# A change to a kernel

A Trainium2 kernel in Tile. Each change is traced through the code before it is run; then its result is given, and at the end why.

## The inputs

From the reference program:

~~~python
D_MODEL = 1024
BATCH = 1
SEQ = 256
DEPTH = 2
CHUNK = 64
MEM_LEN = 256
Q_BLOCK = 128
N_MIXERS = 2
DA_HEADS = 6
DA_HEAD_DIM = 64
DA_WIDTH = DA_HEADS * 2 * DA_HEAD_DIM
HG_HEADS = 6
HG_KEY_DIM = 128
HG_VAL_DIM = 128
HG_KEY_WIDTH = HG_HEADS * HG_KEY_DIM
HG_VAL_WIDTH = HG_HEADS * HG_VAL_DIM
MEM_HEADS = 4
MEM_HEAD_DIM = 64
MEM_WIDTH = MEM_HEADS * MEM_HEAD_DIM
MIX_WIDTH = DA_WIDTH + MEM_WIDTH
D_FF_DENSE = 2816
N_EXPERTS = 8
TOP_K = 2
D_FF_EXPERT = 3584
EPS = 1e-6
MASK_VALUE = -1e30
N_A = (DEPTH + 1) // 2
N_B = DEPTH // 2
F32 = jnp.float32
RET_HEADS = 4
RET_DK = 256
RET_DV = 512
RET_CHUNK = 128
MLA_HEADS = 8
MLA_NOPE = 128
MLA_ROPE = 64
MLA_V = 128
MLA_Q_RANK = 256
MLA_KV_RANK = 256
ATTN_Q_BLOCK = 128
MOBA_HEADS = 16
MOBA_DH = D_MODEL // MOBA_HEADS
MOBA_BLOCK = 256
MOBA_TOPK = 3
MOBA_Q_CHUNK = 32
ROPE_THETA = 10000.0
LN_EPS = 1e-5
RMS_EPS = 1e-6
NEG = -1e30
DN_ALPHA = (2.0 * DEPTH) ** 0.25
DN_BETA = (8.0 * DEPTH) ** -0.25
N_ODD = DEPTH // 2
def setup_inputs(seed=0):
    out = dict(first_inputs(seed))
    for name, value in second_inputs(seed + 1).items():
        if name != "x":
            out[name + "_2"] = value
    for name, value in third_inputs(seed + 2).items():
        if name != "x":
            out[name + "_3"] = value
    return out
def setup_inputs(seed=0):
    import zlib
    import numpy as np
    out = dict(_drawn_inputs(seed))
    spreads = {}
    factors = {'a_mem_norm': 8.0,
     'b_out_norm': 3.324,
     'b_mem_norm': 8.0,
     'q_norm_even_2': 8.0,
     'kv_norm_even_2': 8.0,
     'norm_post_3': 2.958,
     'mlstm_conv_b_3': 2.692}
    for name, (base, spread) in spreads.items():
        noise = np.random.default_rng([zlib.crc32(name.encode()), seed]).standard_normal(out[name].shape)
        drawn = base * np.exp(spread * noise) if base else spread * noise
        out[name] = __import__('jax').numpy.asarray(drawn.astype(out[name].dtype))
    for name, factor in factors.items():
        out[name] = (out[name] * factor).astype(out[name].dtype)
    return out
~~~

## The kernel

This version passes the check below. Parts that the changes do not touch are left out, as marked.

~~~python
import math
from contextlib import ExitStack
import numpy as np
import concourse.bass as bass
import concourse.tile as tile
from concourse import mybir
from concourse._compat import with_exitstack
F32 = mybir.dt.float32
FR = mybir.dt.float32r
BF = mybir.dt.bfloat16
I32 = mybir.dt.int32
U32 = mybir.dt.uint32
U8 = mybir.dt.uint8
AF = mybir.ActivationFunctionType
ALU = mybir.AluOpType
AX = mybir.AxisListType
MUL, ADD, SUB, MAX, MIN = ALU.mult, ALU.add, ALU.subtract, ALU.max, ALU.min
P = 128
S = 256
D = 1024
NEG = -1e30
def f32(a):
    return np.ascontiguousarray(a, dtype=np.float32)
def constants():
# ... lines 25 to 33 left out
    for h in (64, 32, 16, 8, 4, 2, 1):
# ... lines 35 to 37 left out
        second = (i % (2 * h)) >= h
        lo = np.where(second, ref, i)[None, :]
        hi = np.where(second, i, ref)[None, :]
        lev.append((s_ > lo) & (s_ <= hi))
        sel.append(((seg[:, None] == seg[None, :]) & ~second[:, None])[:, second])
    sel.append(np.eye(P) > 0)
    suffix = i[:, None] > i[None, :]
    prefix = i[:, None] <= i[None, :]
# ... lines 46 to 69 left out
class Kern:
    def __init__(self, ctx, tc, ins, cst, out):
# ... lines 72 to 74 left out
        self.V, self.A, self.G, self.T = nc.vector, nc.scalar, nc.gpsimd, nc.tensor
        self.n = 0
        mk = lambda name, bufs, **k: ctx.enter_context(tc.tile_pool(name=name, bufs=bufs, **k))
        self.cp = mk("cp", 1)
        self.xp = mk("xp", 1)
        self.wp = mk("wp", 1)
        self.kp = mk("kp", 1)
# ... lines 82 to 84 left out
        self.NRAW, self.NHI, self.NLO, self.NK, self.NW = 3, 3, 3, 4, 5
        self.XM = 1
        self.x = self.xp.tile([P, 2, D], F32, name="x")
        self.added, self.turn, self.ahead, self.only, self.cut, self.held = (None, 0), 0, [], False, 2, None
        self.later, self.pace, self.spreading = [], 0, False
        self.setup()
    def spread(self, n):
        if not self.spreading:
            self.spreading = True
            for _ in range(min(n, len(self.later))):
                self.later.pop(0)()
            self.spreading = False
    def nm(self, s="t"):
        self.n += 1
        return f"{s}{self.n}"
    def small(self, n, dtype=F32, tag=None):
        return self.sm.tile([P, n], dtype, name=self.nm("s"), tag=tag or f"s{n}", bufs=6)
    def w2(self, shape=(P, 512), dtype=F32, tag="w2", bufs=None):
        return self.tp.tile(list(shape), dtype, name=self.nm("w"), tag=tag, bufs=bufs or self.NW)
    def bank(self, tag, shape=(P, 512), dtype=F32):
        return self.ps.tile(list(shape), dtype, name=self.nm("p"), tag="mm" if tag == "mm" else "q", bufs=4)
    def load(self, dst, src, eng=None):
        (eng or self.nc.sync).dma_start(dst, src)
    def const(self, name, pool=None, shape=None, dtype=F32):
        t = (pool or self.cp).tile(list(shape or self.c[name].shape), dtype, name=self.nm("c"))
        self.load(t, self.c[name])
        return t
    def bcast(self, src, n, pool, eng=None):
        t = pool.tile([P, n], F32, name=self.nm("b"))
        self.load(t, bass.AP(tensor=src.tensor, offset=src.offset, ap=[[0, P], [1, n]]), eng)
        return t
    def setup(self):
        self.ident = self.const("ident")
        self.gains = {}
        self.mem = self.load_mem()
    def load_mem(self):
        mem = self.big("kl", (P, 2, D))
        for m in range(2):
            self.load(mem[:, m], self.i["mem"][0, m * P:(m + 1) * P, :])
        return mem
    def columns(self, specs, pool=None):
# ... lines 126 to 128 left out
        for key, ap, n in specs:
            if rows + n > P:
                groups.append(cur)
                cur, rows = [], 0
            cur.append((key, ap, n, rows))
            rows += n
        groups.append(cur)
        for g in groups:
            tot = g[-1][3] + g[-1][2]
# ... lines 138 to 142 left out
            t = pool.tile([P, tot], F32, name=self.nm("g"))
            self.V.tensor_copy(t, pt[:, :tot])
            for key, ap, n, at in g:
                self.gains[key] = t[:, at:at + n]
    def rsq(self, v, scale=1.0, eps=0.0, mk=None):
        V = self.V
        n = v.shape[1]
        h, y, t = (mk() if mk else self.small(n, tag=f"r{n}") for _ in range(3))
        V.tensor_scalar(y, v, float(scale), float(eps), op0=MUL, op1=ADD)
        V.tensor_scalar(h, v, -0.5 * scale, -0.5 * eps, op0=MUL, op1=ADD)
        V.tensor_scalar(y.bitcast(I32), y.bitcast(I32), 1, None, op0=ALU.arith_shift_right)
        V.tensor_scalar(y.bitcast(I32), y.bitcast(I32), -1.0, float(0x5F3759DF), op0=MUL, op1=ADD)
        for _ in range(3):
            if n == 1:
                V.scalar_tensor_tensor(t, y, y, h, op0=MUL, op1=MUL)
            else:
                V.tensor_tensor(t, y, y, MUL)
                V.tensor_tensor(t, t, h, MUL)
            V.scalar_tensor_tensor(y, t, 1.5, y, op0=ADD, op1=MUL)
        return y
    def sumsq(self, x, w):
        ss = self.small(2)
        for m in range(2):
            junk = self.w2((P, w), BF)
            self.A.activation(junk, x[:, m, :w], AF.Square, accum_out=ss[:, m:m + 1])
        return ss
    def ktile(self):
        a = self.kp.tile([P, 8, S], FR, name=self.nm("kh"), tag="kh", bufs=self.NK)
        b = self.kp.tile([P, 8, S], FR, name=self.nm("kl"), tag="kl", bufs=self.NK)
        return a, b
    def big(self, which, shape, dtype=F32):
        return self.kp.tile(list(shape), dtype, name=self.nm("big"), tag=which, bufs=self.NK)
    def to_k(self, src, nk, kt, k0=0, gain=None, bias=None, scale=1.0):
        hi, lo = kt
        step = 1 if gain is not None else 2
        for k in range(0, nk, step):
            kk = min(step, nk - k)
            pt = self.bank("tp")
            pv = pt.rearrange("p (k t) -> p k t", t=S)
            for j in range(kk):
                for m in range(2):
                    self.T.transpose(pv[:, j, m * P:(m + 1) * P], src[:, m, (k + j) * P:(k + j + 1) * P], self.ident)
            h, l = hi[:, k0 + k:k0 + k + kk], lo[:, k0 + k:k0 + k + kk]
            if bias is not None:
                f = self.w2((P, S), tag="w1", bufs=2)
                if k % 2:
                    self.A.activation(f, pv[:, 0], AF.Identity, scale=gain[:, k:k + 1], bias=bias[:, k:k + 1])
                else:
                    self.V.tensor_scalar(f, pv[:, 0], gain[:, k:k + 1], bias[:, k:k + 1], op0=MUL, op1=ADD)
                self.A.activation(h[:, 0], f, AF.Copy)
                self.V.tensor_tensor(l[:, 0], f, h[:, 0].bitcast(F32), SUB)
            elif gain is not None:
                g = gain[:, k:k + 1]
                self.A.activation(h[:, 0], pv[:, 0], AF.Copy, scale=g)
                self.V.scalar_tensor_tensor(l[:, 0], pv[:, 0], g, h[:, 0].bitcast(F32), op0=MUL, op1=SUB)
            elif scale != 1.0:
                self.A.activation(h, pv[:, :kk], AF.Copy, scale=scale)
                self.V.scalar_tensor_tensor(l, pv[:, :kk], scale, h.bitcast(F32), op0=MUL, op1=SUB)
            else:
                self.A.activation(h, pv[:, :kk], AF.Copy)
                self.V.tensor_tensor(l, pv[:, :kk], h.bitcast(F32), SUB)
    def slot(self):
        pool, n = self.added
        self.turn = (self.turn + 1) % (self.NRAW + n)
        if self.turn < n or self.only:
            return pool.tile([P, 2048], F32, name=self.nm("raw"), tag="raw", bufs=n)
        return self.wp.tile([P, 2048], F32, name=self.nm("raw"), tag="raw", bufs=self.NRAW)
    def plain(self, parts, nk, w, slot=None):
        raw = slot if slot is not None else self.slot()
        rv = raw[:, :nk * w].rearrange("p (k c) -> p k c", k=nk)
        at = 0
        for ap in parts:
            wi = ap.shape[1]
            self.load(rv[:, :, at:at + wi], ap.rearrange("(k p) c -> p k c", p=P))
            at += wi
        return raw
    def hold(self, src, skip=1, n=3):
        one = self.small(1)
        self.V.tensor_copy(one, src)
        self.V.memset(one, 1.0)
        self.held = (one, skip, n)
    def weights(self, parts, nk, w):
        n = nk * w
        raw = (self.ahead.pop(0) if self.ahead else self.plain(parts, nk, w))[:, :n]
        hi = self.wp.tile([P, 2048], FR, name=self.nm("whi"), tag="whi", bufs=self.NHI)[:, :n]
        lo = self.wp.tile([P, 2048], FR, name=self.nm("wlo"), tag="wlo", bufs=self.NLO)[:, :n]
        c = n // self.cut
        for a in range(0, n, c):
            self.A.activation(hi[:, a:a + c], raw[:, a:a + c], AF.Copy)
        for a in range(0, n, c):
            r, h, l = raw[:, a:a + c], hi[:, a:a + c].bitcast(F32), lo[:, a:a + c]
            if self.held and self.held[1] <= 0:
                self.V.scalar_tensor_tensor(l, r, self.held[0], h, op0=MUL, op1=SUB)
            else:
                self.V.tensor_tensor(l, r, h, SUB)
        if self.held:
            t, skip, n = self.held
            self.held = (t, skip - 1, n - 1) if n > 1 else None
        self.spread(self.pace)
        return hi.rearrange("p (k c) -> p k c", k=nk), lo.rearrange("p (k c) -> p k c", k=nk)
    def linear(self, kts, nkt, parts, w, ms=((0, P), (P, P)), bias=None, k_first=0):
        out = [self.bank("mm") for _ in ms]
        step = max(1, min(nkt, 2048 // w))
        for k0 in range(0, nkt, step):
            nk = min(step, nkt - k0)
            wh, wl = self.weights([ap[k0 * P:(k0 + nk) * P, :] for ap in parts], nk, w)
            for o, (a, n) in zip(out, ms):
                for k in range(nk):
                    kh, kl = kts[(k0 + k) // 8]
                    kk = (k0 + k) % 8
                    first, last = k0 + k == 0, k0 + k == nkt - 1 and bias is None
                    self.T.matmul(o[:n, :w], kh[:, kk, a:a + n], wh[:, k], start=first, stop=False)
                    self.T.matmul(o[:n, :w], kh[:, kk, a:a + n], wl[:, k], start=False, stop=False)
                    self.T.matmul(o[:n, :w], kl[:, kk, a:a + n], wh[:, k], start=False, stop=last)
        if bias is not None:
            for o, (a, n) in zip(out, ms):
                self.T.matmul(o[:n, :w], self.ones2[:, :n], bias, start=False, stop=True)
        return out
    def linear_fm(self, kt, ap):
        wh, wl = self.weights([ap], 8, S)
        o = self.bank("mm", (P, 2, S))
        for b in range(2):
            sl = slice(b * P, (b + 1) * P)
            for k in range(8):
                self.T.matmul(o[:, b], wh[:, k, sl], kt[0][:, k], start=(k == 0), stop=False)
                self.T.matmul(o[:, b], wh[:, k, sl], kt[1][:, k], start=False, stop=False)
                self.T.matmul(o[:, b], wl[:, k, sl], kt[0][:, k], start=False, stop=(k == 7))
        return o
    def split_bias(self, wait):
        b = self.w2((120, 124))
        hi = self.w2((120, 124), FR, tag="w1", bufs=2)
        self.V.tensor_copy(b[:, 0:1], wait[:120, 0:1])
        self.load(b, self.i["b_in_3"][0].rearrange("(r c) -> r c", r=120))
        self.V.tensor_copy(hi, b)
        self.V.tensor_tensor(b, b, hi.bitcast(F32), SUB)
        dp = self.ctx.enter_context(self.tc.tile_pool(name="dp", bufs=1, space=bass.MemoryType.DRAM))
        self.brow = dp.tile([2, 14880], F32, name="brow")
        self.load(self.brow[0].rearrange("(r c) -> r c", r=120), hi.bitcast(F32))
        self.load(self.brow[1].rearrange("(r c) -> r c", r=120), b)
    def bias_rows(self, cols):
        r = self.p3.tile([2, 512], FR, name=self.nm("br"), tag="br", bufs=2)
        at = 0
        for c, w in cols:
            self.load(r[:, at:at + w].bitcast(F32), self.brow[:, c:c + w])
            at += w
        return r[:, :at]
    def project(self, kts, chunks, W, done):
        T = self.T
        out = {(m, n): self.bank("mm") for n in range(2) for m in range(2)}
        for k0, nk in chunks:
# ... lines 293 to 305 left out
    def residual(self, kts, chunks, W):
        def done(m, n, o):
            xs = self.x[:, m, n * 512:(n + 1) * 512]
            self.V.tensor_tensor(xs, xs, o, ADD)
        self.project(kts, chunks, W, done)
    def softmax_rows(self, s, G, p, sums):
        nb = self.small(G)
        self.V.tensor_reduce(nb, s, AX.X, MAX, negate=True)
        for g in range(G):
            self.A.activation(p[:, g], s[:, g], AF.Exp, bias=nb[:, g:g + 1], accum_out=sums[:, g:g + 1])
    def causal(self, m, heads, po, dv, sums):
        nk = P * (m + 1)
        G = 512 // nk
        T = self.T
# ... lines 320 to 355 left out
    def transposed(self, blocks, eng=None, bufs=None, tag="w2"):
        pt = self.bank("tp", (P, 4, P))
        for j, b in enumerate(blocks):
            self.T.transpose(pt[:, j], b, self.ident)
        t = self.w2((P, 4, P), tag=tag, bufs=bufs)
        n = len(blocks)
        if eng == "A":
            self.A.activation(t[:, :n], pt[:, :n], AF.Copy)
        else:
            self.V.tensor_copy(t[:, :n], pt[:, :n])
        return t
    def mem_side(self, pool, gain, W):
# ... lines 368 to 371 left out
        self.to_k(mem, 8, mk, gain=self.gains[gain])
        o = self.linear([mk], 8, [W], 512)
        kk = self.w2((P, 2, S))
        v = pool.tile([P, 2, S], F32, name=self.nm("mv"))
# ... lines 376 to 378 left out
        kT = pool.tile([P, 2, S], F32, name=self.nm("mkT"))
        self.fm(kk, 2, kT)
        return kT, v
    def fm(self, src, nb, dst, scale=None, offs=None):
        offs = offs or [b * P for b in range(nb)]
        for b0 in range(0, nb, 2):
# ... lines 385 to 394 left out
    def block1_mix_a(self):
        I, V, A, T, tc = self.i, self.V, self.A, self.T, self.tc
        with tc.tile_pool(name=self.nm("pa"), bufs=1) as pool:
            W = I["a_w_in"][0]
# ... lines 399 to 403 left out
            lv = pool.tile([P, 4, 64], F32, name="lamv")
# ... lines 405 to 412 left out
            neglam = pool.tile([P, 1], F32, name="neglam")
# ... lines 414 to 424 left out
            qm = pool.tile([P, 2, S], F32, name=self.nm("qm"))
            for m in range(2):
                A.activation(qm[:, m], o[m][:, :S], AF.Copy, scale=rq[:, m:m + 1])
            qmT = pool.tile([P, 2, S], F32, name=self.nm("qmT"))
            self.fm(qm, 2, qmT)
            om = pool.tile([P, 2, S], F32, name=self.nm("om"))
            self.mem_attention(kT_m, v_m, qmT, om, 0)
            self.to_k(om, 2, ck, 6)
            for g in range(3):
                cat = pool.tile([P, 2, S], F32, name=self.nm("cat"), tag="cat", bufs=1)
                qk = [pool.tile([P, 2, S], F32, name=self.nm("qk"), tag=f"qk{j}", bufs=1) for j in range(2)]
                qkT = [pool.tile([P, 2, S], F32, name=self.nm("qkT"), tag=f"qkT{j}", bufs=2) for j in range(2)]
                v = pool.tile([P, 2, S], F32, name=self.nm("v"), tag="v", bufs=2)
# ... lines 438 to 484 left out
    def head_rms(self, po, H, r0, gain, dst, gate=None):
        V, A = self.V, self.A
# ... lines 487 to 499 left out
    def block1_dense(self):
        I, V, A = self.i, self.V, self.A
        W, Wd = I["dense_w_gate_up"][0], I["dense_w_down"][0]
        F = 2816
        xk = self.ktile()
        self.to_k(self.x, 8, xk, gain=self.gains["dense_norm"])
        rstd = self.rsq(self.sumsq(self.x, D), 1.0 / D, 1e-6)
        hk = [self.ktile() for _ in range(3)]
        with self.tc.tile_pool(name=self.nm("pd"), bufs=1) as pool:
# ... lines 509 to 516 left out
    def swiglu(self, kts, W, F, rstd, hk, ms):
        V, A, T = self.V, self.A, self.T
# ... lines 519 to 542 left out
    def block1_mix_b(self):
        I, V, A, T, G, tc = self.i, self.V, self.A, self.T, self.G, self.tc
        with tc.tile_pool(name=self.nm("pb"), bufs=1) as pool:
            W = I["b_w_in"][0]
# ... lines 547 to 552 left out
            levsel = pool.tile([P, 7 * 64 + P], U8, name="levsel")
# ... lines 554 to 574 left out
            qm = pool.tile([P, 2, S], F32, name=self.nm("qm"), tag="q")
# ... lines 576 to 583 left out
            fl = pool.tile([P, 2, 768], FR, name="fl")
            A.activation(fh, fz, AF.Copy)
            V.tensor_tensor(fl, fz, fh.bitcast(F32), SUB)
            qmT = pool.tile([P, 2, S], F32, name=self.nm("qmT"), tag="qT", bufs=2)
            self.fm(qm, 2, qmT)
            om = pool.tile([P, 2, S], F32, name=self.nm("om"), tag="cat")
            self.mem_attention(kT_m, v_m, qmT, om, 0)
            self.to_k(om, 2, ck, 6)
            for g in range(3):
                c0 = S * g
                q = pool.tile([P, 2, S], F32, name=self.nm("q"), tag="q", bufs=1)
                v = pool.tile([P, 2, S], F32, name=self.nm("v"), tag="v", bufs=2)
                gt = pool.tile([P, 2, S], F32, name=self.nm("gt"), tag="gt", bufs=1)
# ... lines 597 to 608 left out
                qT = pool.tile([P, 2, S], F32, name=self.nm("qT"), tag="qT", bufs=2)
                kT = pool.tile([P, 2, S], F32, name=self.nm("kT"), tag="kT", bufs=2)
                self.fm(q, 2, qT)
                self.fm(kk[:, :, c0:c0 + S], 2, kT)
                cat = pool.tile([P, 2, S], F32, name=self.nm("cat"), tag="cat", bufs=1)
                ats = []
                for h in range(2):
                    at = pool.tile([P, 3, P], F32, name=self.nm("at"), tag="at", bufs=2)
# ... lines 617 to 619 left out
                    for half in range(2):
                        e = pool.tile([P, 2, 4, P], F32, name=self.nm("e"), tag="e", bufs=2)
# ... lines 622 to 662 left out
    def moe(self):
        I, V, A, T, G, tc = self.i, self.V, self.A, self.T, self.G, self.tc
        E, F = 8, 3584
        with tc.tile_pool(name=self.nm("pe"), bufs=1) as pool:
            tri = self.const("tri", pool)
            iota = self.const("iota", pool)
            rt = pool.tile([P, 8, E], F32, name="router")
# ... lines 670 to 698 left out
            sel = pool.tile([P, 2, E], F32, name="sel")
            cmb = pool.tile([P, 2, E], F32, name="cmb")
            lg, mx, fx, o1, o2 = (pool.tile([P, 2, E], F32, name=f"route{j}") for j in range(5))
            ix = pool.tile([P, 2, 8], U32, name="ix")
# ... lines 703 to 711 left out
            rk = pool.tile([P, 2, E], F32, name="rank")
# ... lines 713 to 723 left out
            th, tl = (pool.tile([P, 2, D], FR, name=self.nm("t")) for _ in range(2))
# ... lines 725 to 739 left out
            W = I["moe_w_gate_up"][0, 0]
            ahead = [self.plain([W[k * P:(k + 4) * P, c:c + 512]], 4, 512,
                                self.wp.tile([P, 2048], F32, name=self.nm("raw"), tag="raw", bufs=self.NRAW))
# ... lines 743 to 752 left out
    def gather(self, e, base, out):
        V, A, T = self.V, self.A, self.T
        pool, th, tl, sel, cmb, rk, iota = self.moe_state
        def places():
            g = pool.tile([P, 2, 2, P], FR, name=self.nm("g"), tag="g", bufs=2)
            for m in range(2):
                for j in range(2):
                    V.tensor_scalar(g[:, m, j], iota[:, base:base + P], rk[:, m, e + j:e + j + 1], sel[:, m, e + j:e + j + 1],
                                    op0=ALU.is_equal, op1=MUL)
            out["g"], out["x"] = g, self.ktile()
        def columns(k):
            g, (hi, lo) = out["g"], out["x"]
            pt = self.bank("tp", (P, 2, S))
            for j, t in enumerate((th, tl)):
                for m in range(2):
                    T.matmul(pt[:, j], t[:, m, k * P:(k + 1) * P], g[:, m].rearrange("p a b -> p (a b)"),
                             start=(m == 0), stop=(m == 1))
            A.activation(hi[:, k], pt[:, 0], AF.Copy)
            V.tensor_copy(lo[:, k], pt[:, 1])
        def back(j):
# ... lines 773 to 776 left out
            gT = pool.tile([P, 2, P], FR, name=self.nm("gT"), tag="gT", bufs=4)
# ... lines 778 to 781 left out
            w = pool.tile([P, 1], F32, name=self.nm("ws"), tag="ws", bufs=4)
# ... lines 783 to 785 left out
    def expert_slots(self, base):
        I, V, A, T, G = self.i, self.V, self.A, self.T, self.G
        E, F = 8, 3584
        got = {}
# ... lines 790 to 809 left out
                def scatter(m, n=n, yh=yh, yl=yl, gT=gT):
                    o = self.bank("tp")
                    T.matmul(o, gT[:, m], yh, start=True, stop=False)
                    T.matmul(o, gT[:, m], yl, start=False, stop=True)
                    xs = self.x[:, m, n * 512:(n + 1) * 512]
                    V.tensor_tensor(xs, xs, o, ADD)
# ... lines 816 to 819 left out
    def angles(self, wait):
        I, V, A = self.i, self.V, self.A
        self.cos = self.bp.tile([P, 2, 160], F32, name="cos")
        self.sin = self.bp.tile([P, 2, 160], F32, name="sin")
# ... lines 824 to 834 left out
        big = 12582912.0
# ... lines 836 to 849 left out
    def rotate(self, x1, x2, o1, o2, cos, sin, n, mk):
        V, G = self.V, self.G
        t1, t2 = (mk(self.w2((P, n))) for _ in range(2))
        V.tensor_tensor(t1, x1, cos, MUL)
        V.tensor_tensor(t2, x2, sin, MUL)
        V.tensor_tensor(o1, t1, t2, SUB)
        t3, t4 = (mk(self.w2((P, n))) for _ in range(2))
        V.tensor_tensor(t3, x2, cos, MUL)
        G.tensor_tensor(t4, x1, sin, MUL)
        V.tensor_tensor(o2, t3, t4, ADD)
    def gate(self, o, dst, scale):
        n = dst.shape[1]
        self.A.activation(dst, o, AF.Copy, scale=scale)
        th = self.w2((P, n))
        self.A.activation(th, dst, AF.Tanh, scale=0.5)
        self.V.scalar_tensor_tensor(dst, th, 1.0, dst, op0=ADD, op1=MUL)
    def block2_even(self):
        I, V, A, T, G, tc = self.i, self.V, self.A, self.T, self.G, self.tc
        W = I["w_in_even_2"][0]
        fn = self.big("kl", (P, D))
        self.load(fn, bass.AP(tensor=I["final_norm"].tensor, offset=I["final_norm"].offset, ap=[[0, P], [1, D]]))
        with tc.tile_pool(name=self.nm("pv"), bufs=1) as pool:
            f4 = lambda *sh: pool.tile([P, *sh], F32, name=self.nm("f"), tag="f4", bufs=6)
            f2 = lambda *sh: pool.tile([P, *sh], F32, name=self.nm("f"), tag="f2", bufs=4)
            xk = self.ktile()
            self.to_k(self.x, 8, xk, gain=self.gains["final_norm"])
            rstd = pool.tile([P, 2], F32, name="rstd")
# ... lines 877 to 901 left out
            rl = pool.tile([P, 4], F32, name="rl")
# ... lines 903 to 916 left out
            for hf in range(2):
                q = pool.tile([P, 2, 768], F32, name=self.nm("q"), tag="q6", bufs=1)
# ... lines 919 to 953 left out
            dec = pool.tile([P, 4, 2, P], F32, name="decay")
# ... lines 955 to 958 left out
            for h in range(4):
# ... lines 960 to 990 left out
                for m in range(2):
                    po = self.bank("at")
                    if m == 0:
                        T.matmul(po, a[:, 0], v[:, 0], start=True, stop=True)
                    else:
                        T.matmul(po, a[:, 1], v[:, 0], start=True, stop=False)
                        T.matmul(po, a[:, 2], v[:, 1], start=False, stop=True)
# ... lines 998 to 1003 left out
                    V.scalar_tensor_tensor(nb, mv[:, 0:1], -1.0, f, op0=MUL, op1=MUL)
                    A.activation(cat[:, m], po, AF.Identity, scale=f, bias=nb)
                    G.tensor_tensor(cat[:, m], cat[:, m], gt[:, m], MUL)
                self.to_k(cat, 4, ckr[h // 2], 4 * (h % 2))
            self.deep_residual([ckr[0], ckr[1], ckc], [(k, 4) for k in (16, 20, 0, 4, 8, 12)], I["w_out_even_2"][0])
        return self.post_norm_even()
    def deep_residual(self, kts, chunks, W):
        alpha = 4.0 ** 0.25
        def done(m, n, o):
            xs = self.x[:, m, n * 512:(n + 1) * 512]
            self.V.scalar_tensor_tensor(xs, xs, alpha, o, op0=MUL, op1=ADD)
        self.project(kts, chunks, W, done)
    def norm_stats(self, m):
        V = self.V
        st, mv = self.small(12), self.small(2)
        for j in range(2):
            V.bn_stats(st[:, 6 * j:6 * j + 6], self.x[:, m, 512 * j:512 * (j + 1)])
        V.bn_aggr(mv, st)
        return self.rsq(mv[:, 1:2], 1.0, 1e-5), mv[:, 0:1]
    def norm_rows(self, i):
        gb = self.big("kl", (P, 2, D))
        for j, n in enumerate(("ln_g_2", "ln_b_2")):
            ap = self.i[n][i]
            self.load(gb[:, j], bass.AP(tensor=ap.tensor, offset=ap.offset, ap=[[0, P], [1, D]]))
        return gb
    def post_norm_even(self):
        V, G = self.V, self.G
        gb = self.norm_rows(0)
        xn = self.big("kh", (P, 2, D))
        fm = []
        for m in range(2):
            f, mu = self.norm_stats(m)
            nb = self.small(1)
            V.scalar_tensor_tensor(nb, mu, -1.0, f, op0=MUL, op1=MUL)
            self.A.activation(xn[:, m], self.x[:, m], AF.Identity, scale=f, bias=nb)
        xk = self.ktile()
        self.to_k(xn, 8, xk, gain=self.gains["ln_g"], bias=self.gains["ln_b"])
        self.hold(xk[1][:, 3, 0:1].bitcast(F32))
        for m in range(2):
            G.tensor_tensor(self.x[:, m], xn[:, m], gb[:, 0], MUL)
            G.tensor_tensor(self.x[:, m], self.x[:, m], gb[:, 1], ADD)
        return xk
    def post_norm_odd(self):
        V = self.V
        gb = self.norm_rows(1)
        for m in range(2):
            f, mu = self.norm_stats(m)
            xm = self.x[:, m]
            V.scalar_tensor_tensor(xm, xm, mu, gb[:, 0], op0=SUB, op1=MUL)
            for h in range(2):
                sl = slice(512 * h, 512 * (h + 1))
                V.scalar_tensor_tensor(xm[:, sl], xm[:, sl], f, gb[:, 1, sl], op0=MUL, op1=ADD)
    def block2_odd(self, xk):
        I, V, A, T, G, tc = self.i, self.V, self.A, self.T, self.G, self.tc
        W = I["w_in_odd_2"][0]
        with tc.tile_pool(name=self.nm("po"), bufs=1) as pool:
            f4 = lambda *sh: pool.tile([P, *sh], F32, name=self.nm("f"), tag="f4", bufs=6)
            qz = [pool.tile([P, 4, S], F32, name=f"qz{j}") for j in range(2)]
# ... lines 1062 to 1066 left out
            for g in range(2):
                rot = []
                for j in range(2):
# ... lines 1070 to 1072 left out
                    for m in range(2):
                        A.activation(t[:, m], o[m], AF.Copy, scale=0.125 if j == 0 else 1.0)
                    tv = t.rearrange("p m (h e) -> p m h e", e=64)
                    rv = r.rearrange("p m (h e) -> p m h e", e=64)
                    self.rotate(tv[:, :, :, :32], tv[:, :, :, 32:], rv[:, :, :, :32], rv[:, :, :, 32:], bc(cp), bc(sp), 512,
                                lambda t: t.rearrange("p (m h e) -> p m h e", m=2, h=8))
                    rot.append(r)
                kT = f4(4, S)
                self.fm(rot[1], 4, kT)
# ... lines 1082 to 1111 left out
    def early(self):
        I = self.i
        self.identb = self.cp.tile([P, P], BF, name="identb")
# ... lines 1115 to 1117 left out
        self.causal_b = self.cp.tile([P, P], BF, name="causalb")
        self.V.tensor_copy(self.causal_b, cz)
        self.ones2 = self.cp.tile([2, P], FR, name="ones2")
        self.V.memset(self.ones2.bitcast(F32), 1.0)
        b = I["b_in_3"][0]
        W = I["mlstm_conv_w_3"][0]
# ... lines 1124 to 1133 left out
    def adaptive(self, pool, wait):
        I, V, T = self.i, self.V, self.T
        c = self.gains["c"]
        self.ada = self.bp.tile([P, 24], F32, name="ada")
        quad = pool.tile([P, 4, P], F32, name="quad")
        self.load(quad, self.c["quad"])
        sums = {}
        def add(n, k):
            w = pool.tile([P, 2, D], F32, name=self.nm("wa"), tag="wa", bufs=2)
            if n == 0 and k < 4:
                V.tensor_copy(w[:, 0, 0:1], wait[:, 0:1])
            self.load(w, I["w_ada_3"][0][k * P:(k + 2) * P, n * D:(n + 1) * D].rearrange("(k p) c -> p k c", p=P))
            if k == 0:
                sums[n] = pool.tile([P, D], F32, name=self.nm("sa"), tag="sa", bufs=2)
                V.tensor_scalar(sums[n], w[:, 0], c[:, 0:1], None, op0=MUL)
            for j in range(2):
                if k + j:
                    V.scalar_tensor_tensor(sums[n], w[:, j], c[:, k + j:k + j + 1], sums[n], op0=MUL, op1=ADD)
        def total(n):
            t = pool.tile([P, D], F32, name=self.nm("st"), tag="st", bufs=1)
            r = pool.tile([P, 32], F32, name=self.nm("sr"), tag="sr", bufs=2)
# ... lines 1155 to 1170 left out
    def tm(self, c0, w, more=()):
        I = self.i
        cols = [(c0, w), *more]
        bias = self.bias_rows(cols)
        return self.linear([self.hk], 8, [I["w_in_3"][0][:, a:a + n] for a, n in cols], sum(n for _, n in cols), bias=bias)
    def narrow(self, cols):
        A, T, V = self.A, self.T, self.V
        w = sum(n for _, n in cols)
        bias = self.bias_rows(cols)
        wh, wl = self.weights([self.i["w_in_3"][0][:, c:c + n] for c, n in cols], 8, w)
        o = self.bank("mm")
        for k in range(8):
            T.matmul(o[:w, :S], wh[:, k], self.hk[0][:, k], start=(k == 0), stop=False)
            T.matmul(o[:w, :S], wh[:, k], self.hk[1][:, k], start=False, stop=False)
            T.matmul(o[:w, :S], wl[:, k], self.hk[0][:, k], start=False, stop=False)
        for m in range(2):
            T.matmul(o[:w, m * P:(m + 1) * P], bias, self.ones2, start=False, stop=(m == 1))
        f = self.w2((P, S), tag="w1", bufs=2)[:w]
        A.activation(f, o[:w, :S], AF.Copy)
# ... lines 1190 to 1192 left out
        t = self.p3.tile([P, 2, w], F32, name=self.nm("na"))
        V.tensor_copy(t, pt[:, :2 * w].rearrange("p (m w) -> p m w", m=2))
        return t
    def branch(self, i, yk, mk=None):
        I, V, A, G = self.i, self.V, self.A, self.G
        for n in range(2):
# ... lines 1199 to 1204 left out
            for m in range(2):
                if i == 0:
                    V.scalar_tensor_tensor(self.merged[:, m, sl], th[m], 1.0, o[m], op0=ADD, op1=MUL)
                else:
                    V.scalar_tensor_tensor(th[m], th[m], 1.0, o[m], op0=ADD, op1=MUL)
                    (V if mk else G).tensor_tensor(self.merged[:, m, sl], self.merged[:, m, sl], th[m], ADD)
            if mk:
                self.to_k(self.merged[:, :, sl], 4, mk, 4 * n, scale=0.5)
    def block3(self):
        I, V, A, T, tc = self.i, self.V, self.A, self.T, self.tc
        xn = self.big("kh", (P, 2, D))
        for m in range(2):
            ss, s1 = self.small(2), self.small(1)
            halves = [slice(0, 512), slice(512, D)]
            for h in range(2):
                A.activation(xn[:, m, halves[h]], self.x[:, m, halves[h]], AF.Square, accum_out=ss[:, h:h + 1])
            V.tensor_tensor(s1, ss[:, 0:1], ss[:, 1:2], ADD)
            rstd = self.rsq(s1, 1.0 / D, 1e-6)
            A.activation(xn[:, m, halves[0]], self.x[:, m, halves[0]], AF.Copy, scale=rstd)
            V.tensor_scalar(xn[:, m, halves[1]], self.x[:, m, halves[1]], rstd, None, op0=MUL)
        self.hk = self.ktile()
        self.to_k(xn, 8, self.hk, gain=self.ada[:, 8:16], bias=self.ada[:, 0:8])
        self.hold(self.hk[1][:, 3, 0:1].bitcast(F32))
        with tc.tile_pool(name=self.nm("p3"), bufs=1) as self.p3:
            u = self.conformer_in()
            self.pace = 6
            yk = self.mlstm()
            self.merged = self.big("kl", (P, 2, D))
            self.branch(0, yk)
            state = self.nsa_in()
# ... lines 1235 to 1242 left out
            self.spread(len(self.later))
            gnp = self.big("kh", (P, D))
            for n in range(2):
                b = self.w2((P, 4, P))
                A.activation(b, self.ada[:, 16 + 4 * n:20 + 4 * n].unsqueeze(2).to_broadcast([P, 4, P]), AF.Copy)
                pt = self.bank("tp", (P, 4, P))
                for j in range(4):
# ... lines 1250 to 1253 left out
            ss = self.small(4)
            t = [self.big("kl", (P, D)) for _ in range(2)]
            def done(m, n, o):
                junk = self.w2((P, 512), BF, tag="w1", bufs=2)
                A.activation(junk, o, AF.Square, accum_out=ss[:, 2 * m + n:2 * m + n + 1])
                sl = slice(n * 512, (n + 1) * 512)
                V.tensor_tensor(t[m][:, sl], o, gnp[:, sl], MUL)
            self.project([mk], [(0, 4), (4, 4)], I["w_out_3"][0], done)
            for m in range(2):
                s1 = self.small(1)
# ... lines 1264 to 1269 left out
    def mlstm(self):
        I, V, A, T, G, pool = self.i, self.V, self.A, self.T, self.G, self.p3
        f4 = lambda *sh: pool.tile([P, *sh], F32, name=self.nm("f"), tag="f4", bufs=3)
        f2 = lambda *sh: pool.tile([P, *sh], F32, name=self.nm("f"), tag="f2", bufs=4)
        tri = pool.tile([P, 4, P], F32, name="tri3")
# ... lines 1275 to 1277 left out
        wt = pool.tile([P, 3, 4, P], F32, name="wt", tag="wt", bufs=1)
        em = pool.tile([P, 2, 4], F32, name="em")
        ci = pool.tile([P, 4, 259], F32, name="ci")
# ... lines 1281 to 1283 left out
        for h in range(4):
            gt, v = f2(2, S), f2(2, S)
            nq = pool.tile([P, S], F32, name=self.nm("nq"), tag="nq", bufs=2)
# ... lines 1287 to 1346 left out
    def mlstm_weights(self, tri, wt, em):
        V, A, T, pool = self.V, self.A, self.T, self.p3
        ig, lf, t = (pool.tile([P, 2, 4], F32, name=self.nm("ig")) for _ in range(3))
# ... lines 1350 to 1353 left out
        A.activation(t, t, AF.Exp, scale=-1.0)
        A.activation(t, t, AF.Ln, bias=1.0)
        V.scalar_tensor_tensor(lf, lf, 0.0, t, op0=MIN, op1=SUB)
# ... lines 1357 to 1361 left out
        bs = pool.tile([P, 4, 4], F32, name="bs")
        V.tensor_copy(bs, pb)
        c = pool.tile([P, 3, 4], F32, name="cs")
# ... lines 1365 to 1367 left out
        mx = pool.tile([P, 3, 4], F32, name="mxs")
# ... lines 1369 to 1384 left out
        A.activation(em, em, AF.Exp, scale=-1.0)
# ... lines 1386 to 1389 left out
    def conformer_in(self):
        I, V, A, G, pool = self.i, self.V, self.A, self.G, self.p3
        W = I["w_in_3"][0]
        bb, cb = self.gains["b_b"], self.gains["dw_b"]
        dw = pool.tile([P, 248], F32, name="dw")
        V.tensor_scalar(dw[:, :128], self.gains["dw0"], 0.5, None, op0=MUL)
        V.tensor_scalar(dw[:, 128:], self.gains["dw1"], 0.5, None, op0=MUL)
        hb = pool.tile([P, 8], F32, name="hb")
        V.tensor_scalar(hb, bb[:, 8:16], 0.5, None, op0=MUL)
        ui = self.big("kl", (P, 8, S))
        u = self.big("kh", (P, 8, S))
        def tap(k, t):
            s, w = 30 - t, dw[:, 8 * t + k:8 * t + k + 1]
            if s == 0:
                A.activation(u[:, k], ui[:, k], AF.Identity, scale=w, bias=cb[:, k:k + 1])
            else:
                V.scalar_tensor_tensor(u[:, k, s:], ui[:, k, :S - s], w, u[:, k, s:], op0=MUL, op1=ADD)
        for g in range(4):
            oa = self.linear_fm(self.hk, W[:, 5128 + S * g:5128 + S * (g + 1)])
            ob = self.linear_fm(self.hk, W[:, 6152 + S * g:6152 + S * (g + 1)])
            for b in range(2):
                k = 2 * g + b
                th = self.w2((P, S), tag="w1", bufs=2)
                A.activation(th, ob[:, b], AF.Tanh, scale=0.5, bias=hb[:, k:k + 1])
                A.activation(ui[:, k], oa[:, b], AF.Identity, bias=bb[:, k:k + 1])
                V.scalar_tensor_tensor(ui[:, k], th, 1.0, ui[:, k], op0=ADD, op1=MUL)
            if g == 2:
                self.few = self.narrow([(5120, 8), (10760, 24)])
        self.later += [lambda k=k, t=t: tap(k, t) for k in range(8) for t in range(30, -1, -1)]
        return u
    def conformer_out(self, u):
        I, V, A, T = self.i, self.V, self.A, self.T
        W = I["w_in_3"][0]
# ... lines 1423 to 1429 left out
        pv = self.bank("at")
# ... lines 1431 to 1458 left out
    def nsa_in(self):
        I, V, A, T, G, pool = self.i, self.V, self.A, self.T, self.G, self.p3
        W = I["w_in_3"][0]
        f4 = lambda *sh: pool.tile([P, *sh], F32, name=self.nm("f"), tag="f4", bufs=3)
        f2 = lambda *sh: pool.tile([P, *sh], F32, name=self.nm("f"), tag="f2", bufs=4)
        N = 15
        bc_ = self.gains["b_c"]
        scale = 128.0 ** -0.5
        both = pool.tile([P, 2, 30], F32, name="both", tag="hT", bufs=2)[:60, 0]
# ... lines 1468 to 1482 left out
        def hidden(j, xb, l0):
            wh, wl = self.weights([I["nsa_cmp_w1_3"][0, j][l0 * P:(l0 + 8) * P, :]], 8, S)
            for l in range(8):
                q = l0 + l
                for w in (wh, wl):
                    T.matmul(hp[j][:60, :S], xb[:, q].rearrange("p g n -> p (g n)"), w[:, l],
                             start=(q == 0 and w is wh), stop=(q == 31 and w is wl))
        def outer(j):
            w2 = pool.tile([P, 2, P], F32, name=self.nm("w2_"), tag="nq", bufs=2)
# ... lines 1492 to 1506 left out
            hT = pool.tile([P, 2, 30], F32, name=self.nm("hT"), tag="hT", bufs=2)
            V.tensor_scalar(hT, pt[:, :2, :30], 0.5, None, op0=MUL)
            pc = self.bank("tp")
            if j == 0:
                c = pool.tile([P, 30], F32, name="kcmp")
# ... lines 1512 to 1514 left out
            else:
                c = pool.tile([N, 2, P], F32, name="vcmp")
# ... lines 1517 to 1521 left out
        cqb = pool.tile([P, 8], F32, name="cqb")
        V.tensor_scalar(cqb, bc_[:, 0:8], scale, None, op0=MUL)
        qT = self.big("kh", (P, 8, S))
        def queries(g):
            o = self.linear_fm(self.hk, W[:, 8200 + S * g:8200 + S * (g + 1)])
            for b in range(2):
                h = 2 * g + b
                A.activation(qT[:, h], o[:, b], AF.Identity, scale=scale, bias=cqb[:, h:h + 1])
# ... lines 1530 to 1556 left out
        ga = pool.tile([P, 2, 8, 3], F32, name="ga")
        A.activation(ga, self.few[:, :, 8:].rearrange("p m (h b) -> p m h b", b=3), AF.Tanh, scale=0.5)
        V.tensor_scalar(ga, ga, 0.5, 0.5, op0=MUL, op1=ADD)
        return (*cm, qT, ks, v, ga)
    def nsa(self, kcmp, vcmp, qT, ks, v, ga):
        I, V, A, T, G, pool = self.i, self.V, self.A, self.T, self.G, self.p3
        f4 = lambda *sh: pool.tile([P, *sh], F32, name=self.nm("f"), tag="f4", bufs=3)
        N = 15
        cmask = pool.tile([P, 2, 2, 16], F32, name="cmask")
# ... lines 1566 to 1594 left out
        def full(g, m, hc, w):
            gsl = ga[:, m, 4 * g:4 * g + 4, :]
            heads = [([(qT[:, 4 * g + h], ks[w][:, g])],
                      lambda k: v[:, k, S * w + P * g:S * w + P * (g + 1)]) for h in range(4)]
            po = self.bank("at")
            sums, r = self.small(4), self.small(4)
            self.causal(m, heads, po, P, sums)
            V.reciprocal(r, sums)
            V.tensor_tensor(r, r, gsl[:, :, 1 + w], MUL)
            for h in range(4):
                hs = slice(h * P, (h + 1) * P)
                V.scalar_tensor_tensor(hc[:, m, hs], po[:, hs], r[:, h:h + 1], hc[:, m, hs], op0=MUL, op1=ADD)
        def gated(g, hc, z):
            for m in range(2):
                G.tensor_tensor(hc[:, m], hc[:, m], z[:, m], MUL)
            if g == 0:
                yk.append(self.ktile())
            self.to_k(hc, 4, yk[0], 4 * g, scale=0.5)
        for g in range(2):
            at = {}
            def first(g=g, at=at):
                at["hc"] = f4(2, 512)
                z = at["z"] = pool.tile([P, 2, 512], F32, name=self.nm("z"), tag="wt", bufs=1)
                o = self.tm(10784 + 512 * g, 512)
                for m in range(2):
                    A.activation(z[:, m], o[m], AF.Tanh, scale=0.5)
                    V.scalar_tensor_tensor(z[:, m], z[:, m], 1.0, o[m], op0=ADD, op1=MUL)
# ... lines 1622 to 1628 left out
    def start(self):
        I = self.i
        self.columns([("a_mem_norm", I["a_mem_norm"], 8), ("a_norm_mix", I["a_norm_mix"], 8)])
    def finish(self):
        self.load(self.out[0].rearrange("(m p) d -> p m d", p=P), self.x)
    def run(self, phases=None):
# ... lines 1635 to 1637 left out
        with tc.tile_pool(name="bp", bufs=1) as self.bp:
# ... lines 1639 to 1650 left out
            if not do("d"):
# ... lines 1652 to 1655 left out
                with tc.tile_pool(name="pd", bufs=1) as pool:
# ... lines 1657 to 1670 left out
_INS = ['x', 'mem', 'a_norm_mix', 'a_w_in', 'a_lam_q1', 'a_lam_k1', 'a_lam_q2', 'a_lam_k2', 'a_subln', 'a_mem_norm',
# ... lines 1672 to 1678 left out
@with_exitstack
def tile_three_blocks(ctx, tc, ins, consts, out):
    Kern(ctx, tc, ins, consts, out).run()
def kernel(**inputs):
# ... lines 1683 to 1686 left out
    def dram(name, a):
        arrays[name] = a
        return nc.dram_tensor(name, a.shape, mybir.dt.from_np(a.dtype), kind="ExternalInput").ap()
    ins = {n: dram(f"in_{n}_dram", np.ascontiguousarray(inputs[n])) for n in _INS}
    consts = {n: dram(f"const_{n}_dram", a) for n, a in constants().items()}
    out = nc.dram_tensor("out_0_dram", (1, S, D), F32, kind="ExternalOutput").ap()
# ... lines 1693 to 1697 left out
~~~

## The check

Each version is built for the chip and then run in the instruction-level simulator with its race detector on. The run must end, and the outputs must be finite and agree with the reference within bounds. A version can fail by a data race, a semaphore race, a deadlock, NaN or inf, wrong values, a read of memory that it has not written, or a refusal by the build. The simulator fills memory that was never written with NaN and refuses most reads of bytes that still belong to an earlier tile. Tile gives a tile its slot at its first write; tiles of one tag take their slots in the order in which the code first writes them, while other ready work may be reordered; a deadlock over slots is found when the kernel is built.

## Change 1, to the kernel above

~~~diff
--- before.py
+++ after.py
@@ -1,5 +1,5 @@
 import math
-from contextlib import ExitStack
+from contextlib import ExitStack, nullcontext
 import numpy as np
 import concourse.bass as bass
 import concourse.tile as tile
@@ -174,6 +174,7 @@
         return self.kp.tile(list(shape), dtype, name=self.nm("big"), tag=which, bufs=self.NK)
     def to_k(self, src, nk, kt, k0=0, gain=None, bias=None, scale=1.0):
         hi, lo = kt
+        done = []
         step = 1 if gain is not None else 2
         for k in range(0, nk, step):
             kk = min(step, nk - k)
@@ -190,17 +191,19 @@
                 else:
                     self.V.tensor_scalar(f, pv[:, 0], gain[:, k:k + 1], bias[:, k:k + 1], op0=MUL, op1=ADD)
                 self.A.activation(h[:, 0], f, AF.Copy)
-                self.V.tensor_tensor(l[:, 0], f, h[:, 0].bitcast(F32), SUB)
+                i = self.V.tensor_tensor(l[:, 0], f, h[:, 0].bitcast(F32), SUB)
             elif gain is not None:
                 g = gain[:, k:k + 1]
                 self.A.activation(h[:, 0], pv[:, 0], AF.Copy, scale=g)
-                self.V.scalar_tensor_tensor(l[:, 0], pv[:, 0], g, h[:, 0].bitcast(F32), op0=MUL, op1=SUB)
+                i = self.V.scalar_tensor_tensor(l[:, 0], pv[:, 0], g, h[:, 0].bitcast(F32), op0=MUL, op1=SUB)
             elif scale != 1.0:
                 self.A.activation(h, pv[:, :kk], AF.Copy, scale=scale)
-                self.V.scalar_tensor_tensor(l, pv[:, :kk], scale, h.bitcast(F32), op0=MUL, op1=SUB)
+                i = self.V.scalar_tensor_tensor(l, pv[:, :kk], scale, h.bitcast(F32), op0=MUL, op1=SUB)
             else:
                 self.A.activation(h, pv[:, :kk], AF.Copy)
-                self.V.tensor_tensor(l, pv[:, :kk], h.bitcast(F32), SUB)
+                i = self.V.tensor_tensor(l, pv[:, :kk], h.bitcast(F32), SUB)
+            done.append(i)
+        return done
     def slot(self):
         pool, n = self.added
         self.turn = (self.turn + 1) % (self.NRAW + n)
@@ -216,28 +219,27 @@
             self.load(rv[:, :, at:at + wi], ap.rearrange("(k p) c -> p k c", p=P))
             at += wi
         return raw
-    def hold(self, src, skip=1, n=3):
-        one = self.small(1)
-        self.V.tensor_copy(one, src)
-        self.V.memset(one, 1.0)
-        self.held = (one, skip, n)
-    def weights(self, parts, nk, w):
-        n = nk * w
-        raw = (self.ahead.pop(0) if self.ahead else self.plain(parts, nk, w))[:, :n]
+    def hold(self, ins, skip=1, n=3):
+        self.held = (ins.ins, skip, n)
+    def split(self, raw):
+        n = raw.shape[1]
         hi = self.wp.tile([P, 2048], FR, name=self.nm("whi"), tag="whi", bufs=self.NHI)[:, :n]
         lo = self.wp.tile([P, 2048], FR, name=self.nm("wlo"), tag="wlo", bufs=self.NLO)[:, :n]
         c = n // self.cut
         for a in range(0, n, c):
             self.A.activation(hi[:, a:a + c], raw[:, a:a + c], AF.Copy)
-        for a in range(0, n, c):
-            r, h, l = raw[:, a:a + c], hi[:, a:a + c].bitcast(F32), lo[:, a:a + c]
-            if self.held and self.held[1] <= 0:
-                self.V.scalar_tensor_tensor(l, r, self.held[0], h, op0=MUL, op1=SUB)
-            else:
-                self.V.tensor_tensor(l, r, h, SUB)
+        after = self.tc.issue_after(self.held[0]) if self.held and self.held[1] <= 0 else nullcontext()
+        with after:
+            for a in range(0, n, c):
+                self.V.tensor_tensor(lo[:, a:a + c], raw[:, a:a + c], hi[:, a:a + c].bitcast(F32), SUB)
         if self.held:
-            t, skip, n = self.held
-            self.held = (t, skip - 1, n - 1) if n > 1 else None
+            t, skip, left = self.held
+            self.held = (t, skip - 1, left - 1) if left > 1 else None
+        return hi, lo
+    def weights(self, parts, nk, w):
+        n = nk * w
+        got = self.ahead.pop(0) if self.ahead else self.plain(parts, nk, w)[:, :nk * w]
+        hi, lo = got if isinstance(got, tuple) else self.split(got)
         self.spread(self.pace)
         return hi.rearrange("p (k c) -> p k c", k=nk), lo.rearrange("p (k c) -> p k c", k=nk)
     def linear(self, kts, nkt, parts, w, ms=((0, P), (P, P)), bias=None, k_first=0):
@@ -1037,8 +1039,7 @@
             V.scalar_tensor_tensor(nb, mu, -1.0, f, op0=MUL, op1=MUL)
             self.A.activation(xn[:, m], self.x[:, m], AF.Identity, scale=f, bias=nb)
         xk = self.ktile()
-        self.to_k(xn, 8, xk, gain=self.gains["ln_g"], bias=self.gains["ln_b"])
-        self.hold(xk[1][:, 3, 0:1].bitcast(F32))
+        self.hold(self.to_k(xn, 8, xk, gain=self.gains["ln_g"], bias=self.gains["ln_b"])[3])
         for m in range(2):
             G.tensor_tensor(self.x[:, m], xn[:, m], gb[:, 0], MUL)
             G.tensor_tensor(self.x[:, m], self.x[:, m], gb[:, 1], ADD)
@@ -1223,8 +1224,7 @@
             A.activation(xn[:, m, halves[0]], self.x[:, m, halves[0]], AF.Copy, scale=rstd)
             V.tensor_scalar(xn[:, m, halves[1]], self.x[:, m, halves[1]], rstd, None, op0=MUL)
         self.hk = self.ktile()
-        self.to_k(xn, 8, self.hk, gain=self.ada[:, 8:16], bias=self.ada[:, 0:8])
-        self.hold(self.hk[1][:, 3, 0:1].bitcast(F32))
+        self.hold(self.to_k(xn, 8, self.hk, gain=self.ada[:, 8:16], bias=self.ada[:, 0:8])[3])
         with tc.tile_pool(name=self.nm("p3"), bufs=1) as self.p3:
             u = self.conformer_in()
             self.pace = 6
~~~

### Trace

1. The hunks, in order.
 - Import: adds `nullcontext`.
 - `to_k`: adds the list `done`. Each of the four branches binds its last VectorE instruction to `i`, and the list is returned. No operand changes.
 - `hold`: drops the `small(1)` tile (tag `s1`, 6 slots), its `tensor_copy` and its `memset`, and stores `ins.ins` instead.
 - `split`: new. It writes `whi` and `wlo`, width `n = raw.shape[1]`.
 - `weights`: takes an ahead entry whole, or a sliced fresh `plain`, and accepts a tuple.
 - `post_norm_even` and `block3`: pass `to_k(...)[3]` to `hold`.

2. Does `to_k(...)[3]` exist and name the right instruction? Both callers pass `gain` and `bias`, so `step = 1 if gain is not None else 2` gives 1 and `range(0, 8, 1)` makes 8 trips.
 - Trip k=0: `f` comes from VectorE, `h[:, 0]` from ScalarE, then `i = self.V.tensor_tensor(l[:, 0], f, ...)`; `done` has length 1.
 - Trip k=3: `k % 2` is 1, so ScalarE makes `f`. The subtract is still on VectorE and becomes `done[3]`.
 - Trip k=7: length 8.
 Index 3 is the writer of `xk[1][:, 3]`, the very column from which the old `hold` copied. The name `i` shadows nothing that `to_k` reads, and callers that discard the list are unaffected.

3. Is `.ins` a legal attribute of what the builder returns? The returned object carries `.then_inc` in ordinary use, so engine calls do return a wrapper around an instruction. The printed lines hold no other use of `.ins`. A missing attribute would stop the build at `post_norm_even`. Nothing printed contradicts the attribute, so this remains a small residual doubt and is not a finding.

4. What ordered the multiplier before, and did any correctness rest on it? The old tile held 1.0, so `scalar_tensor_tensor(l, r, 1.0, h, MUL, SUB)` computed r·1.0 − h. The new `tensor_tensor(lo, raw, hi, SUB)` computes r − h. The values agree, and the FR output with an F32 view of `hi` is the form that the unheld branch already used. Nothing else reads the removed tile in the printed lines: `self.held[0]` was its only reader. The old tile served to delay the split until column 3 was written; that delay is now an edge.

5. The countdown of `held`, by hand, starting at (ins, 1, 3).
 - Call 1: `self.held[1] <= 0` is false, so `nullcontext()` is used; then `left` is 3 and the tuple becomes (ins, 0, 2).
 - Call 2: issue_after is used, and the tuple becomes (ins, -1, 1).
 - Call 3: issue_after is used; `left > 1` is false, so None follows.
 - Call 4: None short-circuits the condition, and `nullcontext()` is used.
 This is the old sequence. Each call makes a new context object, so none is entered twice. Using `left` also keeps `n` intact inside `split`.

6. Could the new edge form a cycle? It runs from a traced-earlier VectorE instruction (the k=3 subtract) to later VectorE subtracts in `split`. For a cycle, the k=3 subtract would have to depend on a later weight split. Its inputs are `f` and `h`, which come from `xn`, the gains and the transposes; its output is the `kl` tile. That tile takes its slot at trip k=0's write, before trip 3. The tag `w1` has two slots, each released by that trip's own ScalarE copy and VectorE subtract; trip 3 needs the slot of trip 1, which the weights do not feed. The old version had the same path: k=3 write, copy, memset, held operand. No new wait appears.

7. A NoSync edge carries no semaphore, so do the data hazards stay guarded? `raw`, `hi` and `lo` are accessed as tile operands. The ScalarE write of `hi` before the VectorE read, the DMA into `raw` before both, and TensorE's reads before slot reuse are all tracked from those accesses. The edge joins two VectorE instructions on disjoint tiles (`kl` and `wlo`), and no bytes pass between them. The Trainium skill warns that VectorE's drain does not make a same-engine read-after-write safe; here the second instruction reads nothing that the first wrote, so nothing rests on the unsynchronised edge.

8. Widths in `weights`. The slice in `self.ahead.pop(0) if self.ahead else self.plain(parts, nk, w)[:, :nk * w]` binds only to the else arm. An ahead entry therefore reaches `split` as the whole [128, 2048] tile. What if its `nk * w` were smaller? Then `hi.rearrange(..., k=nk)` would give c = 2048/nk, not `w`, and ScalarE would read unwritten columns. The printed producer is `self.plain([W[k * P:(k + 4) * P, c:c + 512]], 4, 512, ...)`: 4 · 512 = 2048, fully loaded. With a consumer of the same shape, the rearrange gives c = 512, as before. Other fillings of `ahead`, if any, lie in left-out lines and are not guessed at.

9. Fresh loads: `linear` with `nkt` 8 and w=512 takes step 4, so n=2048, c = 2048 // 2 = 1024 at `cut` 2, with trips at 0 and 1024. `narrow` with 8+24 columns gives w=32 and n=256, so c=128 and trips fall at 0 and 128. Each covers the whole width. A tile's `.shape[1]` is read as in `rsq`. `isinstance(got, tuple)` is false for these, so `split` runs. A tuple producer is not printed; none is needed.

10. Slot order. In `weights` the sequence remains raw load, `whi` write, `wlo` write, then `self.spread`. `split` makes no extra tile, so `NHI`, `NLO` and `NRAW` see the same order. Tag `s1` loses one tile per hold, which only loosens its rotation. PSUM banks and VectorE operand partitions are unchanged.

11. Weighing. No printed line yields a certain fault. Possible ones are a build stop on `.ins`, or an unseen ahead entry narrower than 2048. The riskiest new access is the unsliced ahead tile in `split`, closed for the printed producer by its `4, 512`. The forecast is a pass, with the build refusal as the likeliest alternative.

Verdict before the run: it passes the check (chance of passing: 88 in 100).

### Result

The version passed the check.

## Why change 1 passed

A near version deadlocked:

~~~text
DeadlockException: Deadlock detected!
Tile raw1169_6681 (needed by I-6682, InstDMACopy from kernel.py::107) is waiting for a slot of tag 'raw' of pool 'pe838' (bufs=1); all of that tag's slots are held by raw1166_6661.
Tile big1167_6663 (needed by I-6665, InstActivation from kernel.py::233) is waiting for a slot of tag 'kh' of pool 'kp' (bufs=4); all of that tag's slots are held by kh1060_6105, kh1062_6107, kh1078_6172, kh876_5081.
If the tiles on a line above must be live at the same time, raise bufs= for their tag or give some of them another tag.
  line 1696, in kernel: with tile.TileContext(nc) as tc:
~~~

From that version to this one:

~~~diff
--- before.py
+++ after.py
@@ -224,9 +224,6 @@
     def split(self, raw):
         n = raw.shape[1]
-        if self.only:
-            hi, lo = (self.big(t, (P, 2048), FR)[:, :n] for t in ("kh", "kl"))
-        else:
-            hi = self.wp.tile([P, 2048], FR, name=self.nm("whi"), tag="whi", bufs=self.NHI)[:, :n]
-            lo = self.wp.tile([P, 2048], FR, name=self.nm("wlo"), tag="wlo", bufs=self.NLO)[:, :n]
+        hi = self.wp.tile([P, 2048], FR, name=self.nm("whi"), tag="whi", bufs=self.NHI)[:, :n]
+        lo = self.wp.tile([P, 2048], FR, name=self.nm("wlo"), tag="wlo", bufs=self.NLO)[:, :n]
         c = n // self.cut
         for a in range(0, n, c):
@@ -1043,5 +1040,5 @@
             self.A.activation(xn[:, m], self.x[:, m], AF.Identity, scale=f, bias=nb)
         xk = self.ktile()
-        self.hold(self.to_k(xn, 8, xk, gain=self.gains["ln_g"], bias=self.gains["ln_b"])[1])
+        self.hold(self.to_k(xn, 8, xk, gain=self.gains["ln_g"], bias=self.gains["ln_b"])[3])
         for m in range(2):
             G.tensor_tensor(self.x[:, m], xn[:, m], gb[:, 0], MUL)
@@ -1228,5 +1225,5 @@
             V.tensor_scalar(xn[:, m, halves[1]], self.x[:, m, halves[1]], rstd, None, op0=MUL)
         self.hk = self.ktile()
-        self.hold(self.to_k(xn, 8, self.hk, gain=self.ada[:, 8:16], bias=self.ada[:, 0:8])[1])
+        self.hold(self.to_k(xn, 8, self.hk, gain=self.ada[:, 8:16], bias=self.ada[:, 0:8])[3])
         with tc.tile_pool(name=self.nm("p3"), bufs=1) as self.p3:
             u = self.conformer_in()
~~~

The likeliest place to break was where `split` puts its halves. It keeps `tag="whi"` and `tag="wlo"` in `self.wp`; `NHI` and `NLO` are 3. In the printed code only `split` takes these tags, so a weight split never competes with an activation tile from `ktile`, whose tags "kh" and "kl" have `self.NK` = 4 slots.

The near version drew the halves from those tags under `if self.only:`. Its message shows the result: big1167, needed by I-6665, InstActivation, waits for 'kh', and all four slots are held by tiles named kh, the name `ktile` gives. raw1169, needed by the DMA I-6682, waits for the one 'raw' slot of pool 'pe838', held by raw1166. Likely raw1166 is the tile I-6665 is to read, so it stays held. Likely the ktile holders wait for matmuls that need these weights; their readers are left out. The rule, from the message and the code: tiles live together need enough slots of their tag.

The two `hold` hunks swap index 1 for 3; nothing in the message points to them. Tile found this deadlock while building, so no program reached a chip.

The trace in hindsight. The forecast was right. Step 10 decided it: `split` keeps the order and slots of `NHI`, `NLO` and `NRAW`; the near version gave up the `whi` and `wlo` slots when `self.only` is set. Recounted: 8 trips in step 2, the three-call countdown in step 5, 2048 and 1024, then 256 and 128 in step 9. The run settles step 3's doubt about `.ins`, which the build accepted, and step 8's about narrower ahead entries, where wrong columns would have failed. Steps 8 and 9 left other producers of `ahead` to omitted lines.

To carry over. When a helper that makes tiles is split out or moved to another tag, check which long-lived tiles share that tag's slots, and whether those tiles can be released before the helper's own output is used.
